# A change to a kernel

A Trainium2 kernel in Tile. Each change is traced through the code before it is run; then its result is given, and at the end why.

## The inputs

From the reference program:

~~~python
D_MODEL = 1024
BATCH = 1
SEQ = 512
DEPTH = 2
HEAD_DIM = 64
A_HEADS = 8
A_KV_HEADS = 2
B_GROUPS = ((128, 1), (512, 4), (2048, 16))
B_HEADS_PER_GROUP = 4
B_HEADS = len(B_GROUPS) * B_HEADS_PER_GROUP
GRID_W = 64
ROPE_THETA = 10000.0
Q_BLOCK = 128
N_EXPERTS = 16
N_GROUPS = 4
EXPERTS_PER_GROUP = N_EXPERTS // N_GROUPS
TOP_K = 2
D_EXPERT = 256
LN_EPS = 1e-5
RMS_EPS = 1e-6
DN_ALPHA = (2.0 * DEPTH) ** 0.25
DN_BETA = (8.0 * DEPTH) ** -0.25
A_Q = A_HEADS * HEAD_DIM
A_KV = A_KV_HEADS * HEAD_DIM
B_W = B_HEADS * HEAD_DIM
B_OUT = B_HEADS_PER_GROUP * HEAD_DIM
N_IN = A_Q + 2 * A_KV + 3 * B_W + 2 * D_MODEL
IN_SPLITS = (A_Q, A_Q + A_KV, A_Q + 2 * A_KV, A_Q + 2 * A_KV + B_W,
             A_Q + 2 * A_KV + 2 * B_W, A_Q + 2 * A_KV + 3 * B_W)
kernel_name = "hybrid_gqa_dilated_moe_encoder"
_drawn_inputs = setup_inputs
def setup_inputs(seed: int = 0) -> dict:
    key = jax.random.key(seed)
    ks = jax.random.split(key, 24)
    f32 = jnp.float32
    n = lambda k, shape, sc: jax.random.normal(k, shape, f32) * sc
    d = D_MODEL
    return {
        "x": n(ks[0], (BATCH, SEQ, d), 1.0),
        "c": n(ks[1], (BATCH, d), 1.0),
        "w_ada": n(ks[2], (DEPTH, d, 6 * d), 0.5 * d ** -0.5),
        "b_ada": n(ks[3], (DEPTH, 6 * d), 0.02),
        "w_in": n(ks[4], (DEPTH, d, N_IN), d ** -0.5),
        "q_norm_g": 1.0 + n(ks[5], (DEPTH, HEAD_DIM), 0.02),
        "k_norm_g": 1.0 + n(ks[6], (DEPTH, HEAD_DIM), 0.02),
        "w_branch_a": n(ks[7], (DEPTH, A_Q, d), A_Q ** -0.5),
        "w_branch_b": n(ks[8], (DEPTH, B_OUT, d), B_OUT ** -0.5),
        "w_out": n(ks[9], (DEPTH, d, d), DN_BETA * d ** -0.5),
        "ln1_g": 1.0 + n(ks[10], (DEPTH, d), 0.02),
        "ln1_b": n(ks[11], (DEPTH, d), 0.02),
        "w_router": n(ks[12], (d, N_EXPERTS), d ** -0.5),
        "router_bias": n(ks[13], (N_EXPERTS,), 0.01),
        "w_exp_gate": n(ks[14], (DEPTH, N_EXPERTS, d, D_EXPERT), d ** -0.5),
        "w_exp_up": n(ks[15], (DEPTH, N_EXPERTS, d, D_EXPERT), d ** -0.5),
        "w_exp_down": n(ks[16], (DEPTH, N_EXPERTS, D_EXPERT, d), DN_BETA * D_EXPERT ** -0.5),
        "ln2_g": 1.0 + n(ks[17], (DEPTH, d), 0.02),
        "ln2_b": n(ks[18], (DEPTH, d), 0.02),
    }
def setup_inputs(seed=0):
    import zlib
    import numpy as np
    out = dict(_drawn_inputs(seed))
    spreads = {}
    factors = {'b_ada': 4.042, 'q_norm_g': 25.739, 'k_norm_g': 25.245, 'router_bias': 3.338}
    for name, (base, spread) in spreads.items():
        noise = np.random.default_rng([zlib.crc32(name.encode()), seed]).standard_normal(out[name].shape)
        drawn = base * np.exp(spread * noise) if base else spread * noise
        out[name] = __import__('jax').numpy.asarray(drawn.astype(out[name].dtype))
    for name, factor in factors.items():
        out[name] = (out[name] * factor).astype(out[name].dtype)
    return out
~~~

## The kernel

This version passes the check below. Parts that the changes do not touch are left out, as marked.

~~~python
from contextlib import ExitStack
import numpy as np
import concourse.bass as bass
import concourse.tile as tile
from concourse import mybir
F32 = mybir.dt.float32
F32R = mybir.dt.float32r
BF16 = mybir.dt.bfloat16
I32 = mybir.dt.int32
AF = mybir.ActivationFunctionType
OP = mybir.AluOpType
X = mybir.AxisListType.X
PSUM = bass.MemoryType.PSUM
DRAM = bass.MemoryType.DRAM
P = 128
S = 512
D = 1024
NT = S // P
DEPTH = 2
HD = 64
NE = 16
NG = 4
CAP = 128
LIM = CAP
# ... lines 25 to 31 stand in the diff
    parts = []
    off = [0]
    def add(name, a):
        a = np.asarray(a, np.float32).reshape(P, -1)
        _COLS[name] = (off[0], a.shape[1])
        off[0] += a.shape[1]
        parts.append(a)
    p = np.arange(P)
    add("ident", np.eye(P))
    add("tri", (p[:, None] < p[None, :]))
    row = np.repeat(np.arange(S // 64), 64).astype(np.float32)
    col = np.tile(np.arange(64), S // 64).astype(np.float32)
    inv = (10000.0 ** (-np.arange(0, 32, 2, dtype=np.float64) / 32)).astype(np.float32)
    ang = np.concatenate([row[:, None] * inv, col[:, None] * inv], -1).astype(np.float64)
    cos = np.repeat(np.cos(ang), 2, axis=-1)
    sin = np.repeat(np.sin(ang), 2, axis=-1)
    sin[:, 0::2] *= -1.0
    add("cos", cos.reshape(NT, P, HD).transpose(1, 0, 2))
    add("sin", sin.reshape(NT, P, HD).transpose(1, 0, 2))
    slope = np.exp2(-8.0 * np.arange(1, 13) / 12).astype(np.float32)
    def bias(g, dist, valid):
        b = -slope[4 * g:4 * g + 4, None, None] * dist[None].astype(np.float32)
        b = np.where(valid[None], b, np.float32(NEG))
        return b[[0, 2, 1, 3]].transpose(1, 0, 2)
    d0 = np.abs(np.arange(256)[None, :] - 64 - p[:, None])
    add("bias0", bias(0, d0, d0 <= 64))
# ... lines 58 to 67 stand in the diff
    add("sel", sel)
    add("mhalf", np.full((P, 16), -0.5))
    return np.ascontiguousarray(np.concatenate(parts, 1))
def build(tc, A, out, dbg=None):
    nc = tc.nc
    dbg = dbg or {}
    with ExitStack() as es:
        pool = lambda **k: es.enter_context(tc.tile_pool(**k))
        cst = pool(name="cst", bufs=1)
        wp = pool(name="wp", bufs=2)
        fp = pool(name="fp", bufs=NF4)
        rp = pool(name="rp", bufs=NROW)
        ep = pool(name="ep", bufs=NE8)
        sp = pool(name="sp", bufs=5)
        sm = pool(name="sm", bufs=4)
        ps = pool(name="ps", bufs=1, space=PSUM)
        dr = pool(name="dr", bufs=1, space=DRAM)
        V, ACT, PE, PO, SY = nc.vector, nc.scalar, nc.tensor, nc.gpsimd, nc.sync
        def f4(name, shape, dt=F32):
            return fp.tile([P] + list(shape), dt, tag="f4", name=name)
        def e8(name, shape, dt=F32):
            return ep.tile([P] + list(shape), dt, tag="e8", name=name)
        def sc(name, shape, dt=F32, p=P):
            return sp.tile([p] + list(shape), dt, tag="sc", name=name)
        def small(name, shape, dt=F32, bufs=4, p=P):
            return sm.tile([p] + list(shape), dt, tag=name, name=name, bufs=bufs)
        def pmm(shape, name="mm"):
            return ps.tile(shape, F32, tag="mm", name=name, bufs=2)
        def ptp(shape, name="tp", dt=F32):
            return ps.tile(shape, dt, tag="tp", name=name, bufs=2)
        def pat(shape, name="at"):
            return ps.tile(shape, F32, tag="at", name=name, bufs=4)
        def tcols(t):
            return slice(t * P, (t + 1) * P)
        def dump(name, ap, view):
            if name in dbg:
                SY.dma_start(view(dbg[name]), ap)
        cond = cst.tile([P, 8], F32, name="cond")
        craw = sc("craw", [8])
        SY.dma_start(craw, A["c"].rearrange("o (k p) -> p (o k)", p=P))
        ACT.activation(cond, craw, AF.Sigmoid)
        V.tensor_mul(cond, cond, craw)
        xt = []
        for t in range(NT):
            z = f4(f"x{t}", [D])
            SY.dma_start(z, A["x"][0][tcols(t), :])
# ... lines 114 to 120 stand in the diff
            ct[n] = t
        ident = ct["ident"]
        one = cst.tile([P, 1], F32, name="one")
        V.memset(one, 1.0)
        identr = cst.tile([P, P], F32R, name="identr")
        V.tensor_copy(identr, ident)
        trib = cst.tile([P, P], BF16, name="trib")
# ... lines 128 to 134 stand in the diff
        ACT.dma_start(selc, csrc[:, _COLS["sel"][0]:_COLS["sel"][0] + 2 * P].rearrange("p (a b) -> p a b", a=2))
        V.tensor_copy(selr, selc)
        iotab = cst.tile([P, P], BF16, name="iotab")
        PO.dma_start(iotab, csrc[:, _COLS["iota"][0]:_COLS["iota"][0] + P])
        brows = sc("brows", [P])
        ACT.dma_start(brows[0:96, :], A["b_ada"].rearrange("l (c n) -> (l c) n", n=P))
        bcol = cst.tile([P, 96], F32, name="bcol")
        pb = ptp([P, 96])
        PE.transpose(pb, brows[0:96, :], ident[0:96, 0:96])
        V.tensor_copy(bcol, pb)
        wrt = cst.tile([P, 8, NE], F32, name="wrt")
        rbias = cst.tile([P, NE], F32, name="rbias")
        ACT.dma_start(rbias, A["router_bias"][None, :].to_broadcast([P, NE]))
        y2 = dr.tile([2 * S, D], F32, name="y2")
# ... lines 149 to 163 stand in the diff
            a = shape[0]
            h = 512 // shape[1] if shape[1] < 512 else 1
            hs = []
            if big:
                h = a // 2
                Hb = e8("wHb", shape, F32R)
                Lb = e8("wLb", shape, F32R)
            for i in range(a // h):
                s = slice(i * h, (i + 1) * h)
                if big:
                    H, L = Hb[:, s], Lb[:, s]
                else:
                    H = wp.tile([P, h] + shape[1:], F32R, tag="wH", name="wH", bufs=NWH)
                    L = wp.tile([P, h] + shape[1:], F32R, tag="wL", name="wL", bufs=NWH)
                with ExitStack() as order:
                    for z in behind:
                        order.enter_context(tc.issue_after(z.ins))
                    ACT.copy(H, raw(s))
                    (PO if i in pool else V).tensor_tensor(L, raw(s), H.bitcast(F32), op=OP.subtract)
                hs.append((H, L))
            return lambda k, c: tuple(z[:, k % h, c] for z in hs[k // h])
        def gemm3(o, ks, lf, rf):
            n = len(ks)
            for i, k in enumerate(ks):
                lH, lL = lf(k)
                rH, rL = rf(k)
                PE.matmul(o, lhsT=lH, rhs=rH, start=(i == 0), stop=False)
                PE.matmul(o, lhsT=lH, rhs=rL, start=False, stop=False)
                PE.matmul(o, lhsT=lL, rhs=rH, start=False, stop=(i == n - 1))
        def row_load(src):
            r = rp.tile([P, D], F32, tag="row", name="row")
            ACT.dma_start(r, src.to_broadcast([P, D]))
            return r
        def ada_raw(l, c, h, m, tag="raw"):
            if tag == "e8":
                raw = e8("eraw", [m, 512])
            else:
                raw = wp.tile([P, m, 512], F32, tag="raw", name="araw", bufs=NRAW)
# ... lines 202 to 204 left out
        def ada_mac(acc, raw, k0, m, first, skip=0):
# ... lines 206 to 253 left out
        def stats(src):
            st = small("st", [2, 6])
            for i in range(2):
                V.bn_stats(st[:, i, :], parts(src, i * 512, (i + 1) * 512)[0][0])
            mv = small("mv", [2])
            V.bn_aggr(mv, st.rearrange("p a b -> p (a b)"))
            r = pool_rsqrt("rstd", mv[:, 1:2], LN_EPS, 1.0, 1)
            nb = small("nb", [1])
            PO.tensor_scalar(nb, mv[:, 0:1], r, -1.0, op0=OP.mult, op1=OP.mult)
            return mv[:, 0:1], r, nb
        issued = {}
        def norm(src, name, g, b, st=None, cut=None):
            cut = cut or CUT
            m, r, nb = st or stats(src)
            n = f4(name, [D])
            for p, z in parts(src, cut, D):
                issued["act"] = ACT.activation(n[:, z], p, AF.Identity, bias=nb, scale=r)
            for p, z in parts(src, 0, cut):
                V.scalar_tensor_tensor(n[:, z], p, m, g[:, z], op0=OP.subtract, op1=OP.mult)
            a, z = slice(0, cut), slice(cut, D)
            issued["dve"] = V.scalar_tensor_tensor(n[:, a], n[:, a], r, b[:, a], op0=OP.mult, op1=OP.add)
            if cut < D:
                PO.tensor_tensor(n[:, z], n[:, z], g[:, z], op=OP.mult)
                PO.tensor_tensor(n[:, z], n[:, z], b[:, z], op=OP.add)
            return n
        def plain(src, dst, st=None):
# ... lines 280 to 286 left out
        def transposes(src, dst, n):
            for i in range(n):
                turn(dst[:, i, :], src(i))
        def split_ps(p, H, L):
            ACT.copy(H, p)
            return V.tensor_sub(L, p, H.bitcast(F32))
        def w_block(l, c):
            return wsplit(A["w_in"][l][:, c:c + 256].rearrange("(k p) n -> p k n", p=P), [8, 256])
        def head_first(xt):
# ... lines 296 to 305 left out
            for c in (2, 3, 0, 1):
                raw = ada_raw(0, c, 0, 4, tags.pop(0))
# ... lines 308 to 317 left out
            def apply(k):
                z, H, L = (u[k // 2][:, k % 2, :] for u in (zT, hH, hL))
# ... lines 320 to 323 left out
            W = w_block(0, 0)
# ... lines 325 to 331 left out
        def head_next(l):
            hH = [f4(f"hH{i}", [2, S], F32R) for i in range(4)]
            hL = [f4(f"hL{i}", [2, S], F32R) for i in range(4)]
            def tile_in(t, x, st):
                z = f4("hn", [D])
                plain(x, z, st)
                F = f4("hF", [8, P])
                for q in range(2):
# ... lines 340 to 345 left out
                    for j in range(2 * q, 2 * q + 2):
                        f, H, L = F[:, 2 * j:2 * j + 2, :], hH[j][:, :, tcols(t)], hL[j][:, :, tcols(t)]
# ... lines 348 to 350 left out
        def layer(l, hH, hL, W0, after=None):
# ... lines 352 to 379 left out
            for b in range(3):
                W = wblk(256 * b) if b else W0
# ... lines 382 to 389 left out
            todo = list(ADA[l])
# ... lines 391 to 403 left out
            def fill_b():
                for g in range(3):
                    qkb = e8("qkB", [4, S])
                    for which, lst in ((0, qB), (1, kB)):
                        W = wblk(768 + 768 * which + 256 * g)
                        dst = qkb[:, 2 * which:2 * which + 2, :]
# ... lines 410 to 417 left out
                    W = wblk(2304 + 256 * g)
                    dst = f4("vB", [4, 256])
# ... lines 420 to 436 left out
            def fill_g():
                for j in range(4):
                    dst = e8("gate", [4, S])
                    for b in range(2):
                        W = wblk(3072 + 512 * j + 256 * b)
# ... lines 442 to 458 left out
            def rope(t):
                src = qk[t]
# ... lines 461 to 526 left out
                    AV[key] = rp.tile([P, 4, 256], F32, tag="row", name="pT")
# ... lines 528 to 563 left out
                bt = rp.tile([P, w], F32, tag="row", name="biasB")
# ... lines 565 to 608 left out
            def b_out(g, ii, b):
# ... lines 610 to 625 left out
                for si, (sidx, c0, cw) in enumerate(segs):
                    for u in range(2):
                        i = u + 2 * ii
                        vt = vB[g][0][0:cw, sidx, i * HD:(i + 1) * HD] if sidx < 4 else vB[g][1][0:cw, i * HD:(i + 1) * HD]
# ... lines 630 to 652 left out
            rows = [rp.tile([P, 2, S], F32, tag="row", name=f"st{i}")[0:4] for i in range(2)]
# ... lines 654 to 683 left out
            wrow = [rp.tile([P, 2, S], F32R, tag="row", name=f"wr{i}")[0:8] for i in range(2)]
# ... lines 685 to 691 left out
            aL = [f4(f"aL{i}", [2, S], F32R) for i in range(2)]
            for i in range(2):
                ACT.copy(aH[i], aT[i])
                V.tensor_sub(aL[i], aT[i], aH[i].bitcast(F32))
            ACT.dma_start(wrt, A["w_router"].rearrange("(k p) e -> p k e", p=P))
            ones = sc("ones", [P])
            V.memset(ones, 1.0)
            wsh = sc("wsh", [8, NE])
            col = lambda k: mcol[l, k][:, :, None].to_broadcast([P, 8, NE])
            V.tensor_mul(wsh, wrt, col(3))
            V.tensor_mul(wrt, wrt, col(4))
            wk = sc("wk", [2, NE])
            for i, w in enumerate((wrt, wsh)):
                V.reduce_sum(wk[:, i], w.rearrange("p k e -> p e k"), axis=X)
            pr = ptp([P, 2, NE])
            PE.matmul(pr, lhsT=ones, rhs=wk, start=True, stop=True)
# ... lines 708 to 713 stand in the diff
                    with tc.issue_after(last.ins):
                        ACT.activation(gates[j][:, 2 * b:2 * b + 2], gates[j][:, 2 * b:2 * b + 2], AF.Sigmoid)
            wa = A["w_branch_a"][l]
            wb = A["w_branch_b"][l]
            bH = f4("bH", [2, S], F32R)
            bL = f4("bL", [2, S], F32R)
            def join():
                for i in range(2):
                    for g in range(3):
                        p = pat([P, S], "fb")
                        PE.matmul(p, lhsT=selr[0:8, i, :], rhs=wrow[g], start=True, stop=True)
                        V.tensor_mul(oB[g][:, i, :], oB[g][:, i, :], p)
                    PO.tensor_tensor(oB[0][:, i, :], oB[0][:, i, :], oB[1][:, i, :], op=OP.add)
                    V.tensor_add(oB[0][:, i, :], oB[0][:, i, :], oB[2][:, i, :])
                    dump(f"bT{l}", oB[0][:, i, :], lambda a: a[i * P:(i + 1) * P])
                    ACT.copy(bH[:, i, :], oB[0][:, i, :])
# ... lines 730 to 741 left out
            for b in range(2):
                WB = wsplit(wb[:, 512 * b:512 * b + 512].rearrange("(k p) n -> p k n", p=P), [2, 512])
                for c in range(4):
# ... lines 745 to 752 left out
                    ACT.copy(Hm, ga)
                    V.tensor_sub(Lm, ga, Hm.bitcast(F32))
            r_g1 = row_load(moddr[l, 2])
            r_g = row_load(A["ln1_g"][l:l + 1, :])
            r_b = row_load(A["ln1_b"][l:l + 1, :])
            xr = []
            for t in range(NT):
                z = f4(f"xr{t}", [D])
                ACT.dma_start(z, (A["x"][0] if l == 0 else xdr)[tcols(t), :])
                ACT.mul(z, z, ALPHA)
                xr.append(z)
            WO = [wsplit(A["w_out"][l][:, 256 * b:256 * b + 256].rearrange("(k p) n -> p k n", p=P), [8, 256], big=(b >= 2), pool=WOPO[b])
                  for b in range(4)]
            r_sc2 = row_load(moddr[l, 4])
            r_sh2 = row_load(moddr[l, 3])
            lg = pat([P, NT, NE], "lg")
# ... lines 769 to 775 stand in the diff
                gemm3(p, range(8), lambda k: (mH[k // 2][:, k % 2, tcols(t)], mL[k // 2][:, k % 2, tcols(t)]),
# ... lines 777 to 804 stand in the diff
                if t < NT:
                    tile_x1(t)
                if t >= HLAG:
                    tile_h2(t - HLAG)
            PRE = {}
            def x_src(e, w):
                if (e, w) in PRE:
# ... lines 812 to 848 stand in the diff
                    PE.matmul(pos[:, t, :], lhsT=oneb, rhs=asgb[:, u, :], start=(u == 0), stop=False)
# ... lines 850 to 891 stand in the diff
            cnt = rt("cnt", [1])
            V.reduce_max(cnt, posf[:, NT, :], axis=X)
            cnti = small("cnti", [1], I32, bufs=1)
            V.tensor_copy(cnti, cnt)
            r_g2 = row_load(moddr[l, 5])
            y_ins, YE = [], []
            XE, XS, WD = {}, {}, {}
# ... lines 899 to 909 stand in the diff
                xL = f4("xL", [8, P], F32R)
                for q in range(2):
                    p = ptp([P, 4, P])
                    transposes(lambda i: xe[:, (4 * q + i) * P:(4 * q + i + 1) * P], p, 4)
                    split_ps(p, xH[:, 4 * q:4 * q + 4, :], xL[:, 4 * q:4 * q + 4, :])
# ... lines 915 to 921 stand in the diff
            def x_gate(e):
                p = x_prod(e, "gate")
                a = sc("ea", [256])
                ACT.activation(a, p, AF.Silu)
                WD[e] = a
            def x_up(e):
                a = WD[e]
# ... lines 929 to 950 stand in the diff
                st = PO.indirect_dma_start(
                    out=y2, out_offset=bass.IndirectOffsetOnAxis(ap=vidx[:, e:e + 1], axis=0),
                    in_=ye, in_offset=None, bounds_check=2 * S - 1, oob_is_err=False)
                for o in y_ins:
                    tc.declare_no_dep(st.ins, o.ins, reason="rows are distinct")
                y_ins.append(st)
            G = f4("G", [NKEEP, NT, P])
            def keep_weights():
# ... lines 959 to 967 stand in the diff
                    for t in range(NT):
                        V.tensor_scalar(a[:, t], iotab, posf[:, t, e:e + 1], we[:, 0, t:t + 1], op0=OP.is_equal, op1=OP.mult)
                        PE.transpose(p[:, t], a[:, t], ident)
                    ACT.copy(G[:, i], p)
            def overflow():
# ... lines 973 to 992 stand in the diff
                            xT = rp.tile([P, 8, P], F32, tag="row", name="fxT")
                            for q in range(2):
                                p = ptp([P, 4, P])
                                transposes(lambda i: xe[:, (4 * q + i) * P:(4 * q + i + 1) * P], p, 4)
                                V.tensor_copy(xT[:, 4 * q:4 * q + 4, :], p)
                            pg = pmm([P, 256])
# ... lines 999 to 1005 stand in the diff
                            V.tensor_mul(a, a, pu)
                            V.tensor_scalar(a, a, ovf[:, t, 0:1], None, op0=OP.mult)
                            p = ptp([P, 2, P])
                            transposes(lambda i: a[:, i * P:(i + 1) * P], p, 2)
                            aT2 = fm[:, 256:512].rearrange("p (k n) -> p k n", k=2)
                            V.tensor_copy(aT2, p)
                            for j in range(2):
# ... lines 1013 to 1019 stand in the diff
                        sh = sel
# ... lines 1021 to 1027 stand in the diff
                    x_load(e + AHEAD)
# ... lines 1029 to 1034 stand in the diff
                    x_down(e - 1)
                x_up(e)
                if e + 1 < NE:
                    x_split(e + 1)
            ys = []
            for t in range(NT):
                for k in range(2):
                    y = f4("y", [D])
                    SY.dma_start(y, y2[t * 2 * P:(t + 1) * 2 * P, :].rearrange("(p k) d -> p k d", k=2)[:, k])
                    ys.append((t, k, y))
            def rows_in(n):
                for _ in range(2 * n):
                    t, k, y = ys.pop(0)
                    (PO if t >= PROWS[l] else V).scalar_tensor_tensor(x1[t], y, gm[:, k, t:t + 1], x1[t], op0=OP.mult, op1=OP.add)
            Y, XO = {}, {}
            def add_kept(t, i, start=False, stop=False):
                for j in range(2):
                    PE.matmul(Y[t][j], lhsT=G[:, i, t, :], rhs=YE[i][:, 512 * j:512 * j + 512], start=start, stop=stop)
            def combine_start(t):
                Y[t] = [pat([P, 512], "y") for _ in range(2)]
                for i in range(NKEEP - 1):
                    add_kept(t, i, start=(i == 0))
# ... lines 1057 to 1060 left out
            marks = x_down(NE - 1)
            for n, m in zip(SPLIT[l][1:], marks):
                if n:
                    with tc.issue_after(m.ins):
                        rows_in(n)
            r_g = row_load(A["ln2_g"][l:l + 1, :])
            r_b = row_load(A["ln2_b"][l:l + 1, :])
            nxt = head_next(l + 1) if l + 1 < DEPTH else None
            W0 = w_block(l + 1, 0) if nxt else None
            def combine(t):
# ... lines 1071 to 1075 left out
                Y[t] = Y[t], stats(Y[t])
            def finish(t):
                y, st = Y.pop(t)
                n = norm(y, "xo", r_g, r_b, st, CUT2[l])
                SY.dma_start((xdr if nxt else out[0])[tcols(t), :], n)
                XO[t] = n, nxt and stats(n)
# ... lines 1082 to 1085 left out
                    finish(i - 1)
                if nxt and i >= 2:
                    nxt[2](i - 2, *XO.pop(i - 2))
            return nxt and (*nxt[:2], W0, issued["dve"])
        h = head_first(xt)
# ... lines 1091 to 1108 stand in the diff
PAPAT = ()
PBPAT = ()
PBPO = (1, 3)
OPAT = (1, 3)
# ... lines 1113 to 1125 stand in the diff
        "ln1_g", "ln1_b", "w_router", "router_bias", "w_exp_gate", "w_exp_up", "w_exp_down", "ln2_g", "ln2_b"]
def kernel(**inputs):
    import concourse.bacc as bacc
    from concourse.bass_utils import run_bass_kernel_spmd
    nc = bacc.Bacc("TRN2", target_bir_lowering=False, num_devices=1)
    arrays, A = {}, {}
    for name in _INS:
        a = np.ascontiguousarray(inputs[name])
        arrays[f"in_{name}"] = a
        A[name] = nc.dram_tensor(f"in_{name}", a.shape, mybir.dt.from_np(a.dtype), kind="ExternalInput").ap()
    a = constants()
    arrays["in_consts"] = a
    A["consts"] = nc.dram_tensor("in_consts", a.shape, F32, kind="ExternalInput").ap()
    out = nc.dram_tensor("out_0", (1, S, D), F32, kind="ExternalOutput").ap()
    with tile.TileContext(nc) as tc:
        build(tc, A, out)
    r = run_bass_kernel_spmd(nc, [arrays], core_ids=[0])
    return r.results[0]["out_0"]
~~~

## The check

Each version is built for the chip and then run in the instruction-level simulator with its race detector on. The run must end, and the outputs must be finite and agree with the reference within bounds. A version can fail by a data race, a semaphore race, a deadlock, NaN or inf, wrong values, a read of memory that it has not written, or a refusal by the build. The simulator fills memory that was never written with NaN and refuses most reads of bytes that still belong to an earlier tile. Tile gives a tile its slot at its first write; tiles of one tag take their slots in the order in which the code first writes them, while other ready work may be reordered; a deadlock over slots is found when the kernel is built. The race detector takes semaphore waits and drains, with what follows from them, as order. Queue order serves between TensorE's matmuls and transposes, except in the row-tile case below; on another engine it does not order a compute instruction's write after an earlier compute instruction's read, whatever the distance. It also counts as data races, when nothing orders them, two engines on one PSUM bank and 32-partition quadrant, reads included; two matmuls from different row tiles of one tiling mode into one bank and quadrant; and two Pool instructions in which different Q7 cores both read or both write the same 16 partitions, the cores being counted from each operand's start partition. A wait on an engine's compute instruction covers its earlier compute instructions. Most reads of SBUF or PSUM bytes last written under another tensor's name are refused, padding included.

## Change 1, to the kernel above

~~~diff
--- before.py
+++ after.py
@@ -25,7 +25,6 @@
 ALPHA = float((2.0 * DEPTH) ** 0.25)
 LN_EPS = 1e-5
 RMS_EPS = 1e-6
-FAR = 1.0e6
 NEG = -1.0e30
 _COLS = {}
 def constants():
@@ -58,10 +57,15 @@
     d1 = np.abs(p[None, :] - p[:, None])
     add("bias1", bias(1, 4 * d1, d1 <= 64))
     add("bias2", bias(2, 4 * d1, d1 % 4 == 0))
-    add("tokp", np.stack([2 * p, 2 * p + 1], 1))
-    add("tp1", np.tile(np.arange(1, NT + 1), (P, 1)))
+    enc = np.zeros((P, 2, NT, 2, 2))
+    for k in range(2):
+        for t in range(NT):
+            enc[:, k, t, 0] = 256 * (NT - 1 - t), 128 * (NT - 1 - t)
+            enc[:, k, t, 1, 0] = 256 - 2 * p - k
+            enc[:, k, t, 1, 1] = 128 - p
+    add("enc", enc)
+    add("none", np.tile(np.repeat([2 * S, S], NE), (P, 1)))
     add("iota", np.tile(p, (P, 1)))
-    add("low", np.tile(np.tril(np.ones((4, 4)), -1).reshape(1, 16), (P, 1)))
     sel = np.zeros((P, 2, P))
     for i in range(8):
         sel[i, i % 2, (i % 4 // 2) * 64:(i % 4 // 2) * 64 + 64] = 1.0
@@ -114,7 +118,7 @@
             xt.append(z)
         csrc = A["consts"]
         ct = {}
-        for n in ("ident", "tokp", "tp1", "low", "mhalf"):
+        for n in ("ident", "enc", "none", "mhalf"):
             o, w = _COLS[n]
             t = cst.tile([P, w], F32, name="c_" + n)
             ACT.dma_start(t, csrc[:, o:o + w])
@@ -128,7 +132,6 @@
         PO.dma_start(trib, csrc[:, _COLS["tri"][0]:_COLS["tri"][0] + P])
         oneb = cst.tile([P, P], BF16, name="oneb")
         V.memset(oneb, 1.0)
-        low = ct["low"].rearrange("p (i j) -> p i j", i=4)[:, None]
         selr = cst.tile([P, 2, P], F32R, name="selr")
         mhalf = ct["mhalf"]
         selc = sc("selc", [2, P])
@@ -149,15 +152,15 @@
         mcol = {(l, k): cst.tile([P, 8], F32, name=f"mc{l}_{k}") for l in range(DEPTH) for k in range(6)}
         moddr = {(l, k): dr.tile([1, D], F32, name=f"mod{l}_{k}") for l in range(DEPTH) for k in range(2, 6)}
         xdr = dr.tile([S, D], F32, name="xdr")
-        def wraw(src, shape, tag="raw"):
+        def wraw(src, shape, tag="raw", eng=SY):
             if tag in ("f4", "row"):
                 n = 1024 // shape[1]
                 raws = [(fp if tag == "f4" else rp).tile([P, n] + shape[1:], F32, tag=tag, name="raw4") for _ in range(shape[0] // n)]
                 for i, raw in enumerate(raws):
-                    SY.dma_start(raw, src[:, i * n:(i + 1) * n])
+                    eng.dma_start(raw, src[:, i * n:(i + 1) * n])
                 return lambda s: raws[s.start // n][:, s.start % n:s.start % n + s.stop - s.start]
             raw = wp.tile([P] + shape, F32, tag="raw", name="raw", bufs=NRAW) if tag == "raw" else e8("raw8", shape)
-            SY.dma_start(raw, src)
+            eng.dma_start(raw, src)
             return lambda s: raw[:, s]
         def wsplit(src, shape, big=False, tag="raw", behind=(), pool=()):
             raw = src if callable(src) else wraw(src, shape, tag)
@@ -708,6 +711,18 @@
             rrow = small("rrow", [NE], bufs=1)
             V.tensor_copy(rrow, pr[:, 1])
             V.scalar_tensor_tensor(wrt, pr[:, 0:1].to_broadcast([P, 8, NE]), -1.0 / D, wrt, op0=OP.mult, op1=OP.add)
+            gb1 = small("gb1", [2, 8], bufs=1)
+            for i, n in enumerate(("ln1_g", "ln1_b")):
+                ACT.dma_start(gb1[:, i], A[n][l].rearrange("(k p) -> p k", p=P))
+            V.tensor_mul(wsh, wrt, gb1[:, 1, :, None].to_broadcast([P, 8, NE]))
+            V.tensor_mul(wrt, wrt, gb1[:, 0, :, None].to_broadcast([P, 8, NE]))
+            for i, w in enumerate((wrt, wsh)):
+                V.reduce_sum(wk[:, i], w.rearrange("p k e -> p e k"), axis=X)
+            pr = ptp([P, 2, NE])
+            PE.matmul(pr, lhsT=ones, rhs=wk, start=True, stop=True)
+            brow = small("brow", [NE], bufs=1)
+            V.tensor_copy(brow, pr[:, 1])
+            V.scalar_tensor_tensor(wrt, pr[:, 0:1].to_broadcast([P, 8, NE]), -1.0 / D, wrt, op0=OP.mult, op1=OP.add)
             step(fillg, 100)
             for j in (0, 2, 1, 3):
                 for b in range(2):
@@ -769,7 +784,7 @@
             rt = lambda n, shape: small("rt_" + n, shape, bufs=1)
             sco = rt("sco", [NT, NE])
             h2d = dr.tile([S, D], F32, name=f"h2d{l}")
-            x1 = []
+            x1, r1 = [], []
             def out_block(t, b):
                 cb = slice(256 * b, 256 * b + 256)
                 p = (pat if b in OPAT else pmm)([P, 256], "mo")
@@ -777,28 +792,32 @@
                       lambda k: WO[b](k, slice(0, 256)))
                 y = sc("mix", [256])
                 V.tensor_mul(y, p, r_g1[:, cb])
-                PO.tensor_tensor(xr[t][:, cb], xr[t][:, cb], y, op=OP.add)
+                (V if (t, b) in XDVE else PO).tensor_tensor(xr[t][:, cb], xr[t][:, cb], y, op=OP.add)
             def tile_x1(t):
                 for b in range(1, 4):
                     out_block(t, b)
-                n = norm(xr[t], "x1", r_g, r_b)
-                dump(f"x1_{l}", n, lambda a: a[tcols(t)])
-                x1.append(n)
                 hT = f4("x1T", [8, P])
                 for q in range(2):
                     p = ptp([P, 4, P])
-                    transposes(lambda i: n[:, (4 * q + i) * P:(4 * q + i + 1) * P], p, 4)
+                    transposes(lambda i: xr[t][:, (4 * q + i) * P:(4 * q + i + 1) * P], p, 4)
                     ACT.copy(hT[:, 4 * q:4 * q + 4, :], p)
+                st = stats(xr[t])
+                r1.append(st[1])
+                n = norm(xr[t], "x1", r_g, r_b, st)
+                dump(f"x1_{l}", n, lambda a: a[tcols(t)])
+                x1.append(n)
                 for k in range(8):
                     PE.matmul(lg[:, t, :], lhsT=hT[:, k, :], rhs=wrt[:, k, :], start=(k == 0), stop=(k == 7))
             def tile_h2(t):
                 n = x1[t]
                 st = stats(n)
-                V.scalar_tensor_tensor(sco[:, t], lg[:, t], st[1], rrow, op0=OP.mult, op1=OP.add)
+                V.scalar_tensor_tensor(sco[:, t], lg[:, t], r1[t], brow, op0=OP.mult, op1=OP.add)
+                V.scalar_tensor_tensor(sco[:, t], sco[:, t], st[1], rrow, op0=OP.mult, op1=OP.add)
                 n2 = norm(n, "h2", r_sc2, r_sh2, st, CUTH)
                 dump(f"h2_{l}", n2, lambda a: a[tcols(t)])
                 SY.dma_start(h2d[tcols(t), :], n2)
-                ACT.mul(n, n, ALPHA)
+                if t < NT - 1:
+                    ACT.mul(n, n, ALPHA)
             for t in range(NT):
                 out_block(t, 0)
             for t in range(NT + HLAG):
@@ -812,37 +831,49 @@
                     return PRE.pop((e, w))
                 return A["w_exp_" + w][l, e].rearrange("(k p) n -> p k n", p=P)
             x_shape = lambda w: [2, D] if w == "down" else [8, 256]
-            for e, w, tag in AHEADW:
+            order3 = [(e, w) for e in range(NE) for w in ("gate", "up", "down")]
+            ahead = {(e, w) for e, w, _ in AHEADW}
+            tags = {ew: WPAT[i % len(WPAT)] for i, ew in enumerate(ew for ew in order3 if ew not in ahead)}
+            for e, w, tag in AHEADW[:HOLD]:
                 PRE[e, w] = wraw(x_src(e, w), x_shape(w), tag)
-            ACT.activation(sco, sco, AF.Sigmoid)
+            sig = ACT.activation(sco, sco, AF.Sigmoid)
+            with tc.issue_after(sig.ins):
+                ACT.mul(x1[NT - 1], x1[NT - 1], ALPHA)
             sel = rt("sel", [NT, NE])
             V.tensor_add(sel, sco, rbias[:, None, :].to_broadcast([P, NT, NE]))
             NTG = NT * NG
             g4 = lambda z: z.rearrange("p t (g e) -> p (t g) e", g=NG)
-            cmp = sc("cmp", [2, NTG, 4, 4])
-            def ranks(v, n, dst):
-                d, e = cmp[:, 0, 0:n], cmp[:, 1, 0:n]
-                V.tensor_tensor(d, v[:, :, None, :].to_broadcast([P, n, 4, 4]), v[:, :, :, None].to_broadcast([P, n, 4, 4]),
-                                op=OP.subtract)
-                V.scalar_tensor_tensor(e, d, 0.0, low.to_broadcast([P, n, 4, 4]), op0=OP.is_equal, op1=OP.mult)
-                V.scalar_tensor_tensor(d, d, 0.0, e, op0=OP.is_gt, op1=OP.add)
-                V.reduce_sum(dst, d, axis=X)
+            te = lambda z: z.rearrange("p (t g) e -> p t (g e)", t=NT)
+            def ranks(v, c, dst):
+                for d in range(1, 4):
+                    a, b = v[:, :, 0:4 - d], v[:, :, d:4]
+                    w = 5 * (3 - d) + 1
+                    V.tensor_tensor(c[:, :, 4 * d:4 * d + w:5], a, b, op=OP.is_ge)
+                    V.tensor_tensor(c[:, :, d:d + w:5], b, a, op=OP.is_gt)
+                V.reduce_sum(dst, c.rearrange("p n (i j) -> p n i j", i=4), axis=X)
+            versus = sc("versus", [(NT + 1) * NG, 16])
+            PO.memset(versus, 0.0)
+            two = g4(sel).rearrange("p n (a b) -> p n a b", b=2)
+            mx, mn = rt("mx", [NTG, 2]), rt("mn", [NTG, 2])
+            V.tensor_tensor(mx, two[:, :, :, 0], two[:, :, :, 1], op=OP.max)
+            V.tensor_tensor(mn, two[:, :, :, 0], two[:, :, :, 1], op=OP.min)
+            gs, gs2 = rt("gs", [NT, NG]), rt("gs2", [NT, NG])
+            fl = lambda z: z.rearrange("p t g -> p (t g)")
+            V.tensor_tensor(fl(gs2), mx[:, :, 0], mx[:, :, 1], op=OP.min)
+            V.tensor_tensor(mn[:, :, 0], mn[:, :, 0], mn[:, :, 1], op=OP.max)
+            V.tensor_tensor(fl(gs), mx[:, :, 0], mx[:, :, 1], op=OP.max)
+            V.tensor_tensor(fl(gs2), fl(gs2), mn[:, :, 0], op=OP.max)
+            V.tensor_add(gs, gs, gs2)
+            gr = rt("gr", [NT, NG])
+            ranks(gs, versus[:, NTG:], gr)
             rank = rt("rank", [NTG, 4])
-            ranks(g4(sel), NTG, rank)
-            top = rt("top", [NTG, 4])
-            V.scalar_tensor_tensor(top, rank, 2.0, g4(sel), op0=OP.is_lt, op1=OP.mult)
-            gs = rt("gs", [NT, NG])
-            V.reduce_sum(gs.rearrange("p t g -> p (t g)"), top, axis=X)
-            gr = rt("gr", [NT, NG])
-            ranks(gs, NT, gr)
-            V.scalar_tensor_tensor(rank, gr.rearrange("p t g -> p (t g)")[:, :, None].to_broadcast([P, NTG, 4]), 8.0, rank,
-                                   op0=OP.mult, op1=OP.add)
-            te = lambda z: z.rearrange("p (t g) e -> p t (g e)", t=NT)
+            ranks(g4(sel), versus[:, 0:NTG], rank)
+            V.scalar_tensor_tensor(rank, fl(gr)[:, :, None].to_broadcast([P, NTG, 4]), 8.0, rank, op0=OP.mult, op1=OP.add)
             asgb = small("asgb", [NT, NE], BF16, bufs=1)
             V.tensor_scalar(asgb, te(rank), 2.0, None, op0=OP.is_lt)
-            o1, o2 = rt("o1", [NTG, 4]), rt("o2", [NTG, 4])
-            for k, o in enumerate((o1, o2)):
-                V.tensor_scalar(o, rank, float(k), None, op0=OP.is_equal)
+            o12 = rt("o12", [2, NT, NE])
+            for k in range(2):
+                V.tensor_scalar(o12[:, k], te(rank), float(k), None, op0=OP.is_equal)
             pos = pat([P, NT + 1, NE], "pos")
             for t in range(NT):
                 for u in range(t):
@@ -850,42 +881,40 @@
                 PE.matmul(pos[:, t, :], lhsT=trib, rhs=asgb[:, t, :], start=(t == 0), stop=True)
             for u in range(NT):
                 PE.matmul(pos[:, NT, :], lhsT=oneb, rhs=asgb[:, u, :], start=(u == 0), stop=(u == NT - 1))
-            posf = rt("posf", [NT + 1, NE])
-            V.tensor_copy(posf, pos)
-            tmp = rt("tmp", [NT, NE])
+            src = sc("src", [2 * NT, 4, NE], BF16)
+            enc = ct["enc"].rearrange("p (n i) -> p n i", i=4)
+            for k in range(2):
+                n = slice(NT * k, NT * k + NT)
+                V.tensor_mul(src[:, n], o12[:, k][:, :, None, :].to_broadcast([P, NT, 4, NE]),
+                             enc[:, n, :, None].to_broadcast([P, NT, 4, NE]))
+            tmp = rt("tmp", [2, NT, NE])
             sv = rt("sv", [2, 2, NT])
-            for k, o in enumerate((o1, o2)):
-                V.tensor_mul(tmp, te(o), posf[:, 0:NT, :])
-                V.reduce_sum(sv[:, k, 0, :], tmp, axis=X)
-            src = small("src", [2, NT, 2, NE], BF16, bufs=1)
-            for k, o in enumerate((o1, o2)):
-                V.tensor_scalar(src[:, k, :, 0, :], te(o), ct["tokp"][:, k:k + 1], None, op0=OP.mult)
-                V.tensor_mul(src[:, k, :, 1, :], te(o), ct["tp1"][:, :, None].to_broadcast([P, NT, NE]))
+            V.tensor_mul(tmp, o12, pos[:, None, 0:NT, :].to_broadcast([P, 2, NT, NE]))
+            V.reduce_sum(sv[:, 0], tmp, axis=X)
             mp = pat([P, 2, NE], "mp")
+            ats = sc("ats", [2 * NT, P], BF16)
             for k in range(2):
                 for t in range(NT):
-                    at = small("at", [P], BF16, bufs=2)
-                    V.tensor_scalar(at, iotab, sv[:, k, 0, t:t + 1], None, op0=OP.is_equal)
-                    PE.matmul(mp, lhsT=at, rhs=src[:, k, t], start=(k == 0 and t == 0), stop=(k == 1 and t == NT - 1))
-            un = rt("un", [NE])
-            V.tensor_scalar(un, mp[:, 1, :], 0.0, FAR, op0=OP.is_equal, op1=OP.mult)
-            row = rt("row", [NE])
-            V.tensor_scalar(row, mp[:, 1, :], 256.0, -256.0, op0=OP.mult, op1=OP.add)
-            V.tensor_add(row, row, mp[:, 0, :])
-            vidx = small("vidx", [NE], I32, bufs=1)
-            V.tensor_add(vidx, row, un)
-            tidx = small("tidx", [NE], I32, bufs=1)
-            order1 = V.tensor_scalar(tidx, vidx, 1, None, op0=OP.logical_shift_right)
-            for k, o in enumerate((o1, o2)):
-                V.tensor_mul(tmp, te(o), sco)
-                V.reduce_sum(sv[:, k, 1, :], tmp, axis=X)
+                    at = ats[:, NT * k + t]
+                    V.tensor_scalar(at, iotab, sv[:, 0, k, t:t + 1], None, op0=OP.is_equal)
+                    for i in range(2):
+                        PE.matmul(mp, lhsT=at, rhs=src[:, NT * k + t, 2 * i:2 * i + 2], start=(k == 0 and t == 0 and i == 0),
+                                  stop=(k == 1 and t == NT - 1 and i == 1))
+            vt = small("vt", [2, NE], I32, bufs=1)
+            order1 = V.tensor_tensor(vt, ct["none"].rearrange("p (i e) -> p i e", i=2), mp, op=OP.subtract)
+            vidx, tidx = vt[:, 0], vt[:, 1]
+            with tc.issue_after(order1.ins):
+                V.tensor_mul(tmp, o12, sco[:, None].to_broadcast([P, 2, NT, NE]))
+                posf = rt("posf", [NT + 1, NE])
+                V.tensor_copy(posf, pos)
+            V.reduce_sum(sv[:, 1], tmp, axis=X)
             den = rt("den", [NT])
-            V.tensor_add(den, sv[:, 0, 1, :], sv[:, 1, 1, :])
+            V.tensor_add(den, sv[:, 1, 0, :], sv[:, 1, 1, :])
             V.reciprocal(den, den)
             gt = rt("gt", [2, NT])
-            V.tensor_mul(gt, sv[:, :, 1, :], den[:, None, :].to_broadcast([P, 2, NT]))
+            V.tensor_mul(gt, sv[:, 1], den[:, None, :].to_broadcast([P, 2, NT]))
             gm = rt("gm", [2, NT])
-            V.tensor_scalar(gm, sv[:, :, 0, :], float(LIM), None, op0=OP.is_lt)
+            V.tensor_scalar(gm, sv[:, 0], float(LIM), None, op0=OP.is_lt)
             V.tensor_mul(gm, gm, gt)
             go = rt("go", [2, NT])
             V.tensor_sub(go, gt, gm)
@@ -899,11 +928,11 @@
             def x_load(e):
                 xe = f4("xe", [D])
                 PO.memset(xe, 0.0)
-                PO.indirect_dma_start(
+                XE[e] = xe
+                return PO.indirect_dma_start(
                     out=xe, out_offset=None, in_=h2d,
                     in_offset=bass.IndirectOffsetOnAxis(ap=tidx[:, e:e + 1], axis=0),
                     bounds_check=S - 1, oob_is_err=False)
-                XE[e] = xe
             def x_split(e):
                 xe = XE.pop(e)
                 xH = f4("xH", [8, P], F32R)
@@ -915,7 +944,7 @@
                 XS[e] = xH, xL
             def x_prod(e, w):
                 xH, xL = XS[e]
-                W = wsplit(x_src(e, w), x_shape(w))
+                W = wsplit(x_src(e, w), x_shape(w), tag=tags.get((e, w)), behind=[order1] if (e, w) in BEHIND else [])
                 p = pmm([P, 256])
                 gemm3(p, range(8), lambda k: (xH[:, k, :], xL[:, k, :]), lambda k: W(k, slice(0, 256)))
                 return p
@@ -929,22 +958,52 @@
                 p = x_prod(e, "up")
                 XS.pop(e)
                 V.tensor_mul(a, a, p)
-                W = wsplit(x_src(e, "down"), x_shape("down"), big=True, pool=DPOOL if e >= DPOOL0 else (), behind=[order1] if e < 2 else [])
+                raw = x_src(e, "down")
+                if not callable(raw):
+                    raw = wraw(raw, x_shape("down"), tags[e, "down"])
+                W = {}
+                for j in range(2):
+                    for k in range(2):
+                        w = raw(slice(k, k + 1))[:, :, 512 * j:512 * j + 512]
+                        if (k, j) in dsplit(e):
+                            w = wsplit(lambda s: w, [1, 512], behind=[order1] if e < 2 else [], pool=(0,) if (k, j) in DPOOL else ())
+                            W[k, j] = w(0, slice(0, 512))
+                        else:
+                            W[k, j] = w[:, 0]
                 WD[e] = a, W
+            def dsplit(e):
+                return DS[e % len(DS)]
             def x_down(e):
                 a, W = WD.pop(e)
                 p = ptp([P, 2, P])
                 transposes(lambda i: a[:, i * P:(i + 1) * P], p, 2)
-                eH = sc("eH", [2, P], F32R)
-                eL = sc("eL", [2, P], F32R)
-                marks = [split_ps(p, eH, eL)]
+                marks = []
+                if len(dsplit(e)) < 4:
+                    eT = sc("eT", [2, P])
+                    marks = [(ACT.copy if ETA else V.tensor_copy)(eT, p)]
+                if dsplit(e):
+                    eH = sc("eH", [2, P], F32R)
+                    eL = sc("eL", [2, P], F32R)
+                    marks = [split_ps(p, eH, eL)]
                 keep = e >= NE - NKEEP
                 ye = rp.tile([P, D], F32, tag="row", name="yk") if keep else f4("ye", [D])
                 for j in range(2):
                     js = slice(512 * j, 512 * j + 512)
                     p = pmm([P, 512])
-                    gemm3(p, range(2), lambda k: (eH[:, k, :], eL[:, k, :]), lambda k: W(k, js))
-                    marks.append(V.tensor_mul(ye[:, js], p, r_g2[:, js]))
+                    todo = []
+                    for k in range(2):
+                        if isinstance(W[k, j], tuple):
+                            H, L = W[k, j]
+                            todo += [(eH[:, k], H), (eH[:, k], L), (eL[:, k], H)]
+                        else:
+                            todo.append((eT[:, k], W[k, j]))
+                    for i, (a, w) in enumerate(todo):
+                        PE.matmul(p, lhsT=a, rhs=w, start=(i == 0), stop=(i == len(todo) - 1))
+                    if keep or j not in YACT:
+                        marks.append(V.tensor_mul(ye[:, js], p, r_g2[:, js]))
+                    else:
+                        ACT.copy(ye[:, js], p)
+                        PO.tensor_tensor(ye[:, js], ye[:, js], r_g2[:, js], op=OP.mult)
                 if keep:
                     YE.append(ye)
                     return marks
@@ -959,9 +1018,8 @@
                 for i in range(NKEEP):
                     e = NE - NKEEP + i
                     we = rt("we", [2, NT])
-                    for k, o in enumerate((o1, o2)):
-                        V.tensor_mul(we[:, k], te(o)[:, :, e], gm[:, k])
-                        V.tensor_sub(gm[:, k], gm[:, k], we[:, k])
+                    V.tensor_mul(we, o12[:, :, :, e], gm)
+                    V.tensor_sub(gm, gm, we)
                     V.tensor_add(we[:, 0], we[:, 0], we[:, 1])
                     a = sc("ae", [NT, P])
                     p = ptp([P, NT, P])
@@ -973,20 +1031,24 @@
                 rv = nc.values_load(cnti[0:1, 0:1], min_val=0, max_val=S,
                                     skip_runtime_bounds_check_because="a count of tokens")
                 with tc.If(rv > LIM):
-                    ovf = te(top)
-                    for k, o in enumerate((o1, o2)):
-                        V.tensor_mul(tmp, te(o), go[:, k, :, None].to_broadcast([P, NT, NE]))
-                        if k == 0:
-                            V.tensor_copy(ovf, tmp)
-                        else:
-                            V.tensor_add(ovf, ovf, tmp)
+                    ovf = sco
+                    V.tensor_mul(tmp, o12, go[:, :, :, None].to_broadcast([P, 2, NT, NE]))
+                    V.tensor_add(ovf, tmp[:, 0], tmp[:, 1])
                     with tc.For_i(0, NE, 1) as e:
-                        fg = wp.tile([P, 8, 256], F32, tag="raw", name="fg", bufs=NRAW)
-                        SY.dma_start(fg, A["w_exp_gate"][l][bass.ds(e, 1)].rearrange("o (k p) n -> p (o k) n", p=P))
-                        fu = wp.tile([P, 8, 256], F32, tag="raw", name="fu", bufs=NRAW)
-                        SY.dma_start(fu, A["w_exp_up"][l][bass.ds(e, 1)].rearrange("o (k p) n -> p (o k) n", p=P))
-                        fd = wp.tile([P, 2, D], F32, tag="raw", name="fd", bufs=NRAW)
-                        SY.dma_start(fd, A["w_exp_down"][l][bass.ds(e, 1)].rearrange("o (k p) n -> p (o k) n", p=P))
+                        def blocks(w, tags, view):
+                            r = []
+                            for i, tag in enumerate(tags):
+                                z = wp.tile([P, 512], F32, tag=tag, name="f" + w, bufs=NWH)
+                                SY.dma_start(*view(z, A["w_exp_" + w][l][bass.ds(e, 1)], i))
+                                r.append(z)
+                            return r
+                        pair = lambda z, a, i: (z.rearrange("p (k n) -> p k n", k=2),
+                                                a[:, 256 * i:256 * i + 256].rearrange("o (k p) n -> p (o k) n", p=P))
+                        fg = blocks("gate", ["wH"] * 4, pair)
+                        fu = blocks("up", ["wL"] * 4, pair)
+                        fd = [f4(f"fd{k}", [D]) for k in range(2)]
+                        for k in range(2):
+                            SY.dma_start(fd[k], A["w_exp_down"][l][bass.ds(e, 1)][0, P * k:P * k + P])
                         for t in range(NT):
                             xe = rp.tile([P, D], F32, tag="row", name="fx")
                             SY.dma_start(xe, h2d[tcols(t), :])
@@ -999,7 +1061,7 @@
                             pu = pmm([P, 256])
                             for q, w in ((pg, fg), (pu, fu)):
                                 for k in range(8):
-                                    PE.matmul(q, lhsT=xT[:, k, :], rhs=w[:, k, :], start=(k == 0), stop=(k == 7))
+                                    PE.matmul(q, lhsT=xT[:, k, :], rhs=w[k // 2][:, 256 * (k % 2):256 * (k % 2) + 256], start=(k == 0), stop=(k == 7))
                             fm = rp.tile([P, D], F32, tag="row", name="fm")
                             a = fm[:, 0:256]
                             ACT.activation(a, pg, AF.Silu)
@@ -1013,7 +1075,7 @@
                                 js = slice(512 * j, 512 * j + 512)
                                 py = pmm([P, 512])
                                 for k in range(2):
-                                    PE.matmul(py, lhsT=aT2[:, k, :], rhs=fd[:, k, js], start=(k == 0), stop=(k == 1))
+                                    PE.matmul(py, lhsT=aT2[:, k, :], rhs=fd[k][:, js], start=(k == 0), stop=(k == 1))
                                 yt = fm[:, 512:1024]
                                 V.tensor_mul(yt, py, r_g2[:, js])
                                 V.tensor_add(x1[t][:, js], x1[t][:, js], yt)
@@ -1021,7 +1083,12 @@
                         V.tensor_copy(sh[:, :, 0:NE - 1], ovf[:, :, 1:NE])
                         V.tensor_copy(ovf[:, :, 0:NE - 1], sh[:, :, 0:NE - 1])
             for e in range(AHEAD):
-                x_load(e)
+                i = x_load(e)
+                if e == 0:
+                    first = i
+            with tc.issue_after(first.ins):
+                for e, w, tag in AHEADW[HOLD:]:
+                    PRE[e, w] = wraw(x_src(e, w), x_shape(w), tag, PO)
             x_split(0)
             for e in range(NE):
                 if e + AHEAD < NE:
@@ -1029,6 +1096,8 @@
                 if e == EKEEP:
                     keep_weights()
                 if e == EIF:
+                    for ew in [ew for ew in order3[3 * e:] if ew not in PRE][:NPRE]:
+                        PRE[ew] = wraw(x_src(*ew), x_shape(ew[1]), tags[ew])
                     overflow()
                 x_gate(e)
                 if e > 0:
@@ -1091,18 +1160,26 @@
         for l in range(DEPTH):
             h = layer(l, *h)
 NF4 = 16
+XDVE = ((3, 3),)
+BEHIND = ((0, "gate"), (0, "up"))
+HOLD = 10
+YACT = ()
+ETA = True
+NPRE = 4
+DS = (((0, 1), (1, 1)),)
+WPAT = ("e8",) * 5 + ("raw",) * 4
 ALAG = 2
 NKZ = 3
 NE8 = 5
 NROW = 5
 SPLIT = ((1, 1, 0, 2), (1, 1, 0, 2))
-PROWS = (4, 4)
+PROWS = (3, 3)
 EKEEP = 2
 EIF = 5
 HLAG = 0
 CUTH = 896
 CEARLY = (0, 0)
-DPOOL = (1,)
+DPOOL = ()
 DPOOL0 = 2
 F32T = True
 WOPO = ((), (), (), ())
@@ -1113,13 +1190,13 @@
 NKEEP = 2
 NRAW = 4
 AHEADW = ((0, "gate", "raw"), (0, "up", "raw"), (0, "down", "raw"), (1, "gate", "raw"), (1, "up", "f4"), (1, "down", "f4"),
-          (2, "gate", "e8"), (2, "up", "f4"), (3, "gate", "row"))
+          (2, "gate", "e8"), (2, "up", "e8"), (2, "down", "e8"), (3, "gate", "e8"), (3, "up", "e8"), (3, "down", "row"))
 RLAG = 1
 RSTEP = 1
 AHEAD = 2
 CUT = 896
 NPE = 1
-CUT2 = (1024, 1024)
+CUT2 = (896, 896)
 ADA = ((4, 5, 8, 9, 6, 7, 10, 11, 14, 15, 12, 13, 16, 17), (8, 9, 6, 7, 10, 11))
 NWH = 6
 _INS = ["x", "c", "w_ada", "b_ada", "w_in", "q_norm_g", "k_norm_g", "w_branch_a", "w_branch_b", "w_out",
~~~

### Trace

1. The hunks, in order.
   - Constants: `tokp`, `tp1`, `low` and `FAR` go; `enc` (32 columns) and `none` (32 columns) come.
   - `wraw` takes an issuing engine.
   - Router: `gb1`, a second `wsh`/`wrt`/`pr` pass, `brow`.
   - `tile_x1` transposes `xr[t]`; `r1` keeps its scale; one `out_block` moves to Vector.
   - `AHEADW` is split at `HOLD`; `tags` cycles `e8` and `raw`.
   - Ranking is rebuilt on `versus`; `o12`, `src`, `ats`, `mp` and `vt` replace the index code.
   - `x_up`/`x_down` mix F32R and F32 weights; the overflow loop uses `wH`, `wL` and `f4`; prefetch is added at `EIF`.
   - Settings: `PROWS`, `CUT2`, `DS`, `WPAT` and others.

2. Does `enc` decode to the right row? For choice k and tile t the two matmuls add `256*(3-t)` and `256-2p-k`, giving 1024-256t-2p-k. `none` minus that is 2*(128t+p)+k. The second column gives 512-(128t+p), so the token. At t=0, p=0, k=0: 1024 gives 0. At t=3, p=127, k=1: 0+1 gives 1023. An empty slot gives 1024 and 512, past `2 * S - 1` and `S - 1`, hence skipped. The bf16 entries are at most 256, or are 256, 384, 512, 768: all exact. Indices are correct.

3. The `mp` group has `start` only at k=0,t=0,i=0 and `stop` at the last. Every matmul covers the whole [P,2,16], so no column depends on stale bits. `vt` has one PSUM input, as the Trainium skill's PSUM page requires (a second would read as zeros). `pos` broadcast in `tmp` is likewise the only PSUM input.

4. `ranks`: for d=1, `c[4:15:5]` is 4, 9, 14 (row i+1, column i) and `c[1:12:5]` is 1, 6, 11 (row i, column i+1). For d=2: 8, 13 and 2, 7. For d=3: 12 and 3. That is twelve cells; the diagonal 0, 5, 10, 15 is never written there. Could it be NaN? `PO.memset(versus, 0.0)` covers all 20 rows first, under the same name. `is_ge` for the later index keeps the lower index ahead in ties. `gs` is max(mx) plus max(min(mx), max(mn)), the two largest of four. Shapes [P,16,4] and [P,4,4] agree.

5. Router algebra: lg is now `xr` times g·wrt with its column mean removed, so the mean of `xr` drops out. `sco = (lg*r1 + brow)*st[1] + rrow`. `wsh` takes b times the already centred `wrt` before `wrt` is scaled by g. `pr` is reallocated after `rrow` was copied. `gb1` uses the same element layout as the `craw` load. `r1[t]` has four slots if its tag is like the others; HLAG is 0, so `tile_h2(t)` consumes it at once.

6. Tags: `AHEADW` holds all twelve weights of experts 0 to 3, so index 0 is (4, gate). Then (4,*), (5,gate), (5,up) are `e8`; (5,down), (6,*) are `raw`. At `EIF`=5 the four prefetches are (5,gate), (5,up), (5,down), (6,gate); with (4,down) still held for `x_down(4)` that is three `e8` and two `raw`, within 5 and 4. `AHEADW` itself wants five `e8`, four `raw`, four `f4` and two `row`. Those releases come from earlier code, `WO` included. `tags.get` yields None for expert 0, where the source is callable and the tag is unused.

7. `wH`: do the overflow blocks deadlock? `x_up(4)` splits (0,1) and (1,1), two `wH` and two `wL`, held until `x_down(4)`, which comes after `overflow()`. The loop writes four of each. 2+4=6 equals `NWH`, so it just fits. `x_gate(e+1)` likewise writes four beside two. In `f4` at e=5: `x1` 4, `G` 1, `xe` 2, `xH`/`xL` 2, `fd` 2, which is 11 of 16 plus draining `ye`. Rows there: `r_g2`, `fx`, `fxT`, `fm`, within the 5, since (3,down) ended with `x_down(3)` at e=4.

8. `sc` in `x_down(e-1)`: `ea(e-1)`, `ea(e)`, `eT`, `eH`, `eL` make five, the pool's five. The oldest ends with the transposes, so the next write advances. `ats` is 8*128*2=2048 bytes, equal to `ae`; no growth.

9. Mixed group: j=0 runs two F32 matmuls on `eT` and raw; j=1 runs six F32R matmuls. Since `DS` splits only j=1, no group actually mixes dtypes. In `w = wsplit(lambda s: w, ...)` the lambda runs inside `wsplit`, before `w` is rebound. `p` is read by Scalar and Vector; Tile orders same-bank readers. `marks` has three entries, matching `SPLIT[l][1:]`.

10. Overflow views: row block i holds chunks 2i and 2i+1, and the matmul reads `w[k // 2]` at `256 * (k % 2)`: k=0, 3, 7 give tiles 0, 1, 3 and halves 0, 1, 1. `ovf = sco` is rewritten only after `sv[:, 1]` has been reduced from it.

11. `tmp` is rewritten after `order1`, and its earlier reader is the `sv[:, 0]` reduction on the same engine. Queue order alone would not do, but Tile tracks that WAR itself. The late `ACT.mul` on `x1[NT - 1]` follows the readers in `tile_h2` by the same tracking.

12. `PROWS` of 3 sends `scalar_tensor_tensor` for t=3 to GpSimd, a path not taken at 4. Operands are `x1`, `y`, `gm`, all SBUF, so the PSUM ban does not touch it. All start at partition 0, so each core stays on its own partitions. Whether the builder takes this opcode there, the Trainium skill does not say. `CUT2` of 896 makes Scalar read PSUM `Y`; GpSimd touches only `n`, `g` and `b`, all in SBUF. `parts` over two PSUM tiles is among the left-out lines.

13. The forecast is a pass. The riskiest new allocation is the overflow's four `wH` beside two held ones, closed by `NWH = 6`. The leftover doubt is the GpSimd `scalar_tensor_tensor` and a slot cycle in unseen lines.

Verdict before the run: it passes the check (chance of passing: 77 in 100).

### Result

The version was refused by the build.

~~~text
ValueError: I-7695: Engine Pool is invalid for TensorScalarPtr instruction. Must be DVE. A scalar_tensor_tensor runs only on the Vector engine (DVE), and the compiler refuses the program. Use nc.vector.scalar_tensor_tensor
  line 1218, in kernel: build(tc, A, out)
  line 1161, in build: h = layer(l, *h)
  line 1134, in layer: rows_in(n)
  line 1117, in rows_in: (PO if t >= PROWS[l] else V).scalar_tensor_tensor(x1[t], y, gm[:, k, t:t + 1], x1[t], op0=OP.mult, op1=OP.add)
~~~

## Trying a fix

The message refuses `scalar_tensor_tensor` on the Pool engine; it exists only on Vector. `rows_in` picks `PO if t >= PROWS[l] else V`. `NT` is 4, so t runs 0 to 3. With `PROWS` at (4, 4) that test never held; the change to (3, 3) makes it hold at t=3, for both k. Step 12 names this path and leaves the opcode open. A repair can supply the same multiply and add in instructions that Pool takes: `tensor_scalar` with a pointer scalar, as `nb` in `stats` uses, then `tensor_tensor`, as `norm` uses. Setting `PROWS` back would also build, but it would drop the move of tile 3 to Pool. No other printed line calls the opcode on `PO`.

~~~diff
--- before.py
+++ after.py
@@ -1115,5 +1115,9 @@
                 for _ in range(2 * n):
                     t, k, y = ys.pop(0)
-                    (PO if t >= PROWS[l] else V).scalar_tensor_tensor(x1[t], y, gm[:, k, t:t + 1], x1[t], op0=OP.mult, op1=OP.add)
+                    if t >= PROWS[l]:
+                        PO.tensor_scalar(y, y, gm[:, k, t:t + 1], None, op0=OP.mult)
+                        PO.tensor_tensor(x1[t], x1[t], y, op=OP.add)
+                    else:
+                        V.scalar_tensor_tensor(x1[t], y, gm[:, k, t:t + 1], x1[t], op0=OP.mult, op1=OP.add)
             Y, XO = {}, {}
             def add_kept(t, i, start=False, stop=False):
~~~

Both Pool instructions have their operands in SBUF from partition 0, and each `y` is read only here, so scaling it in place needs no new tile and costs no slot. Rounding the product before the add hardly matters. The refusal stopped the trace in layer 0, so slot allocation, the rest of that layer and all of layer 1 are untested: a slot cycle, a race or the two-bank `CUT2` path may still show. Chance of passing: 77 in 100.

The patched version passed the check.

The patched version was built and passed, though not run on a chip. The patch cures the fault: tile 3 stays on Pool in allowed instructions, with two in place of each fused one, so four instead of two per layer. "Setting `PROWS` back would also build" was not run, so it is unproven. That "each `y` is read only here" holds for the printed lines; some of `combine` and its neighbours are left out.

## Why change 1 failed

The rule comes from the builder: the fused multiply and add of `scalar_tensor_tensor` may be issued only on the Vector engine. With `PROWS` at (4, 4), before the change, the conditional always chose `V`, so that version did not build its Pool branch. The illegal choice is met while the kernel is traced, before any simulation.

On a chip. The build refuses this version, so no program exists and nothing reaches a chip.

The trace in hindsight. Step 12 reached the exact line and engine, then left the legality of the opcode open, and step 13 named it only as a leftover doubt beside a forecast of a pass.

Memory and partition ranges were checked; the opcode was not. The printed code gave a hint, not proof: its other `scalar_tensor_tensor` calls shown are on `V`, while `PO` gets `tensor_tensor`, `tensor_scalar`, `memset` and DMA. `norm` even gives `PO` a separate multiply and add. A newly live engine choice with no precedent deserved more weight than a chance of 77 left for it.

The patched version keeps the lines of step 7 and `NWH = 6`, and its pass does not contradict the `wH` arithmetic there. Step 9's reading that j=0 and j=1 form separate groups, neither of which mixes dtypes, also holds.

To carry over. When a constant changes so that a conditional engine choice such as `PO if ... else V` takes its other branch for the first time, check that the opcode is allowed on that engine: `scalar_tensor_tensor` is refused on Pool.
